# A change to a kernel

A Trainium2 kernel in raw Bass for eight cores. Each change is traced through the code before it is run; then its result is given, and at the end why.

## The inputs

From the reference program:

~~~python
D_MODEL = 1024
BATCH = 4
SEQ = 8192
DEPTH = 1
CHUNK = 64
MIX_WIDTH = D_MODEL
CONV_WIDTH = MIX_WIDTH // 2
CONV_GROUPS = 8
CONV_K = 3
GMLP_WIDTH = MIX_WIDTH - CONV_WIDTH
GMLP_HEADS = 8
GMLP_HEAD_DIM = GMLP_WIDTH // GMLP_HEADS
GMLP_BLOCK = 128
D_FF = 4 * D_MODEL
IN_PROJ = 3 * CONV_WIDTH + 2 * GMLP_WIDTH
EPS = 1e-6
kernel_name = "hybrid_conv_gmlp_parallel_block"
def setup_inputs(seed: int = 0) -> dict:
    key = jax.random.key(seed)
    ks = jax.random.split(key, 16)
    f32 = jnp.float32
    nrm = lambda k, shape, scale: (jax.random.normal(k, shape, f32) * scale)
    return {
        "x": jax.random.normal(ks[0], (BATCH, SEQ, D_MODEL), f32),
        "norm1_g": 1.0 + nrm(ks[1], (DEPTH, D_MODEL), 0.02),
        "w_in": nrm(ks[2], (DEPTH, D_MODEL, IN_PROJ), D_MODEL ** -0.5),
        "conv_w": nrm(ks[3], (DEPTH, CONV_WIDTH, CONV_K), CONV_K ** -0.5),
        "gmlp_ln_g": 1.0 + nrm(ks[4], (DEPTH, GMLP_WIDTH), 0.02),
        "gmlp_ln_b": nrm(ks[5], (DEPTH, GMLP_WIDTH), 0.02),
        "gmlp_ws": nrm(ks[6], (DEPTH, GMLP_HEADS, GMLP_BLOCK, GMLP_BLOCK), GMLP_BLOCK ** -0.5),
        "gmlp_bs": 1.0 + nrm(ks[7], (DEPTH, GMLP_HEADS, GMLP_BLOCK), 0.02),
        "out_norm_conv_g": 1.0 + nrm(ks[8], (DEPTH, CONV_WIDTH), 0.02),
        "out_norm_gmlp_g": 1.0 + nrm(ks[9], (DEPTH, GMLP_WIDTH), 0.02),
        "w_out": nrm(ks[10], (DEPTH, MIX_WIDTH, D_MODEL), MIX_WIDTH ** -0.5),
        "norm2_g": 1.0 + nrm(ks[11], (DEPTH, D_MODEL), 0.02),
        "w_up": nrm(ks[12], (DEPTH, D_MODEL, D_FF), D_MODEL ** -0.5),
        "w_down": nrm(ks[13], (DEPTH, D_FF, D_MODEL), D_FF ** -0.5),
        "final_g": 1.0 + nrm(ks[14], (D_MODEL,), 0.02),
    }
~~~

## The kernel

This version passes the check below. Parts that the changes do not touch are left out, as marked.

~~~python
import contextlib
import itertools
import numpy as np
import concourse.bass as bass
import concourse.mybir as mybir
from concourse.bass_utils import run_bass_kernel_spmd
F32 = mybir.dt.float32
BF16 = mybir.dt.bfloat16
ALU = mybir.AluOpType
AF = mybir.ActivationFunctionType
NCORES = 8
D = 1024
# ... lines 13 to 15 left out
MT = 512
NMT = TOK // MT
NGRP = NMT // 2
# ... lines 19 to 26 left out
        self.e = e
        self.had = {}
    def wait_ge(self, sem, value):
        if value > self.had.get(id(sem), 0):
            self.e.wait_ge(sem, value)
            self.had[id(sem)] = value
def step(work, n=1):
# ... lines 34 to 46 stand in the diff
        out[key] = (i, ad, n)
        ad += n - 1
    return out
def root_counts():
    order = []
# ... lines 52 to 59 stand in the diff
FAST = {(g, p) for g in range(NGRP) for p in range(3)}
FASTU = {(g, p) for g in range(NGRP) for p in (1, 2)}
MATS = ("B11", "B21", "T1", "T2", "T3", "B22", "T4")
PRODUCT = {"B11": "P1", "B21": "P2", "B22": "P3", "T4": "P4", "T1": "P5", "T2": "P6", "T3": "P7"}
T_ORDER = ("T1", "T3", "T2", "T4")
T_PIECES = (("", 0), ("u", 1), ("", 1), ("u", 2), ("", 2))
UNITS = 16
def ring_plan():
    place, held, count, at, old = {}, {}, [0] * UNITS, 0, [None] * UNITS
    for g in range(NGRP):
        names = [("V", 2), ("X", 2), ("CB", 4), ("U", 2), ("O", 4)]
        for p in range(4):
            names += [(("u" + m, p), 1) for m in MATS] if (g, p) in FASTU else [(("up", p), 4)]
            names += [((m, p), 1) for m in MATS] if (g, p) in FAST else [(("dn", p), 4)]
        for name, n in names:
            by_unit = g > 0 or name not in ("V", "X", "CB", "U") and name[0].lstrip("u") not in ("T1", "T3", "T4")
            units = []
            for i in range(n):
                u = (at + i) % UNITS
                count[u] += by_unit
                units.append((u, count[u]))
# ... lines 81 to 85 left out
def build_program():
# ... lines 87 to 103 left out
    ROOTS = root_counts()
    U = {}
    es = contextlib.ExitStack()
    with es:
        def sb(name, shape, dt):
            return es.enter_context(nc.sbuf_tensor(name, shape, dt))
        def sem(name):
            return es.enter_context(nc.semaphore(name))
        X = [sb(f"X{i}", [128, 8, MT], F32) for i in range(3)]
# ... lines 113 to 116 left out
        RS = [sb(f"RS{i}", [128, MT], F32) for i in range(2)]
        RSF = [sb(f"RSF{i}", [128, MT], F32) for i in range(2)]
# ... lines 119 to 138 left out
        LNR = sb("LNR", [128, 4], F32)
# ... lines 140 to 150 left out
        WSF = [RSF[i][:, :].rearrange("p (h i) -> p h i", h=4) for i in range(2)]
# ... lines 152 to 166 left out
        s_wq = {(n, j): sem(f"wq_landed_{n}{j}") for n in ("X", "CB", "U") for j in range(4 if n == "CB" else 2)}
# ... lines 168 to 178 left out
        s_sq = sem("squares")
# ... lines 180 to 186 left out
        s_vh = sem("v_normed")
        s_hh = sem("halo_normed")
        s_hr = sem("halo_rstd")
        s_hq = sem("halo_squared")
        s_ch = sem("halo_c")
        s_tap = sem("conv_tap")
# ... lines 193 to 198 stand in the diff
        s_tx = sem("tail_added")
        s_ts = sem("tail_squared")
        s_tf = sem("tail_scaled")
        s_dv = sem("dve_own")
        s_ac = sem("act_own")
        def pcol(base, k):
# ... lines 205 to 223 left out
        def at_value(m, p, fc):
            plain = [(h, pp) for h in range(NGRP) for pp in range(4) if (h, pp) not in FASTU]
            return 8 * plain.index((m // 2, p)) + fc + 1
        def root_unused(q, i):
            for (k, m), j in ROOTS.items():
                if j == i - 2 and k == "fn":
                    q.wait_ge(s_fn, 8 * m + 8)
                elif j == i - 2 and k[0] == "y":
                    q.wait_ge(s_yn[m % 2], yn_value(m, k[1], 3))
        def width(name):
            return 1024 if name in ("CB", "O") or name[0] in ("up", "dn") else 512
# ... lines 235 to 239 left out
        SM_PLAIN = (("S3", 0), ("S3", 1), ("S1", 0), ("S2", 0), ("S4", 0), ("S1", 1), ("S2", 1), ("S4", 1))
        SM_FAST = (("S1", 0), ("S2", 0), ("S3", 0), ("S4", 0), ("S1", 1), ("S2", 1), ("S3", 1), ("S4", 1))
        def sm_count(g, p, name, h):
            order = SM_FAST if (g, p) in FASTU else SM_PLAIN
            return 8 * sorted(FAST).index((g, p)) + order.index((name, h)) + 1
# ... lines 245 to 254 left out
        def last_read(g, name):
# ... lines 256 to 260 left out
            if name[0] in ("up", "dn"):
                return (name[0], b, name[1], 7)
            up = "u" if name[0][0] == "u" else ""
            return (up + PRODUCT[name[0].lstrip("u")], g, name[1], 3)
# ... lines 265 to 272 left out
        def _(e):
# ... lines 274 to 311 left out
            def stat(key, m):
                i, ad, n = SUMS[key, m]
                ps, done = take((key, m), SB)
                q.wait_ge(s_ad, ad + n - 1)
                ones = ONESE if n == 4 else ONESD
                e.matmul(ps[:, :], lhsT=ones[:, :], rhs=SSUM[i % 2][:, :], start=True, stop=True).then_inc(done, 1)
            def stat_le(m):
# ... lines 319 to 321 left out
                else:
                    src = SSUM[SUMS["n1", m][0] % 2]
# ... lines 324 to 338 left out
            def v_tile(m, ts, between=None):
                g, hm = m // 2, m % 2
                for t in ts:
                    if between:
                        between(t)
                    ps, done = take(("v", m, t))
                    for k in range(8):
                        wait_ht(m, False, k)
                        if g > 0:
                            wait_w(g, "V", k)
                        ins = e.matmul(ps[:, :], lhsT=HT[:, hm, k, t * 128:(t + 1) * 128], rhs=weight(g, "V", k, 0, 512),
                                       start=k == 0, stop=k == 7)
                    ins.then_inc(done, 1)
# ... lines 352 to 404 left out
            def out_proj(m, stats, early=0):
                split = []
                for dc in range(early):
                    split.append(take(("out", m, dc)))
                    out_part(m, dc, range(0, 4), *split[dc])
                for dc in range(8):
                    if dc in stats:
                        stats[dc]()
                    if dc < early:
                        out_part(m, dc, range(4, 8), *split[dc])
                    else:
                        out_part(m, dc, range(8), *take(("out", m, dc)))
            def up(m, p, stats=()):
                hm = m % 2
                for fc in range(8):
                    if fc in stats:
                        stats[fc]()
                    ps, done = take(("up", m, p, fc))
                    for k in range(8):
                        wait_w(m // 2, ("up", p), k)
                        wait_ht(m, True, k)
                        ins = e.matmul(ps[:, :], lhsT=weight(m // 2, ("up", p), k, fc * 128),
                                       rhs=HT[:, hm, k, :], start=k == 0, stop=k == 7)
                    ins.then_inc(done, 1)
            def down(m, p, close=False, stats=()):
                hm = m % 2
                def part(dc, ks, ps, done):
                    q.wait_ge(s_at[hm], at_value(m, p, ks[-1]))
                    project(ps[:, :], done, m // 2, ("dn", p), dc * 128, lambda k: ATY[:, hm * 8 + k, :], ks)
                two = []
                if close:
                    two = [take(("dn", m, p, dc)) for dc in range(2)]
                    for ks in (range(0, 6), range(6, 8)):
                        for dc in range(2):
                            part(dc, ks, *two[dc])
                for dc in range(len(two), 8):
                    if dc in stats:
                        stats[dc]()
                    part(dc, range(8), *take(("dn", m, p, dc)))
            def product(up, g, p, step, mat, j, rhs, ready, bank=None):
                ps, done = take((up + step, g, p, j), bank)
                for k in range(4):
                    ready(k)
                    wait_w(g, (up + mat, p), k)
                    ins = e.matmul(ps[:, :], lhsT=weight(g, (up + mat, p), k, 128 * j), rhs=rhs(k),
                                   start=bank is None and k == 0, stop=k == 3, skip_group_check=True)
                ins.then_inc(done, 1)
            def fast_up(g, p, stats=()):
                def scaled(h, lo):
                    return lambda k: q.wait_ge(s_hs[h], 8 * g + lo + k + 1)
                def summed(name):
                    return lambda k: q.wait_ge(s_us, us_count(g, name, k // 2))
                def s_rhs(name):
                    return lambda k: us(name, k // 2)[:, k % 2, :]
                def at(step, j):
                    return U["u" + step, g, p, j][0]
                for u, pair in enumerate(((0, 1), (2, 3))):
                    for j in pair:
                        product("u", g, p, "P1", "B11", j, lambda k: HT[:, 0, k, :], scaled(0, 0))
                        product("u", g, p, "P2", "B21", j, lambda k: HT[:, 0, 4 + k, :], scaled(0, 4))
                    for j in pair:
                        product("u", g, p, "P6", "T2", j, s_rhs("S2"), summed("S2"), at("P1", j))
                    if u in stats:
                        stats[u]()
                    for j in pair:
                        product("u", g, p, "P5", "T1", j, s_rhs("S1"), summed("S1"))
                        product("u", g, p, "P7", "T3", j, s_rhs("S3"), summed("S3"), at("P1", j))
                    for j in pair:
                        product("u", g, p, "P4", "T4", j, lambda k: HT[:, 1, 4 + k, :], scaled(1, 4), at("P1", j))
                        product("u", g, p, "P3", "B22", j, s_rhs("S4"), summed("S4"), at("P5", j))
            def fast_down(g, p):
                a, b = 2 * g, 2 * g + 1
                def acts(quad):
                    def ready(k):
                        if (g, p) in FASTU:
                            q.wait_ge(s_c[quad], quad_base(g, p) + k + 1)
                        else:
                            q.wait_ge(s_at[quad[0] == "2"], at_value((a, b)[quad[0] == "2"], p, k + 4 * (quad[1] == "2")))
                    return ready
                def summed(name):
                    return lambda k: q.wait_ge(s_sm, sm_count(g, p, name, k // 2))
                def at(step, j):
                    return U[step, g, p, j][0]
                for pair in ((0, 1), (2, 3)):
                    for j in pair:
                        product("", g, p, "P1", "B11", j, lambda k: ATY[:, k, :], acts("11"))
                    for j in pair:
                        product("", g, p, "P2", "B21", j, lambda k: ATY[:, 4 + k, :], acts("12"))
                    for j in pair:
                        product("", g, p, "P5", "T1", j, lambda k: SM[:, k, :], summed("S1"))
                        product("", g, p, "P6", "T2", j, lambda k: SM[:, 4 + k, :], summed("S2"), at("P1", j))
                    for j in pair:
                        product("", g, p, "P7", "T3", j, lambda k: SM[:, 8 + k, :], summed("S3"), at("P1", j))
                        product("", g, p, "P3", "B22", j, lambda k: SM[:, 12 + k, :], summed("S4"), at("P5", j))
                    for j in pair:
                        product("", g, p, "P4", "T4", j, lambda k: ATY[:, 12 + k, :], acts("22"), at("P1", j))
            q.wait_ge(s_cst, 1)
            warm(120, SB)
            ss = take(("n1", 0), SB)
# ... lines 504 to 533 left out
            v_tile(1, (3,))
            ss = take(("n1", 1), SB)
# ... lines 536 to 558 left out
            stat("ya", 0)
            conv_part(1, 2, "C")
            conv_part(1, 3, "C")
            stat("yb", 0)
            conv_part(1, 2, "B")
            conv_part(1, 3, "B")
            for c in range(4):
                su(1, c)
            for g in range(NGRP):
# ... lines 568 to 574 stand in the diff
                    for c in range(4):
                        if c == 1:
                            stat("n1", b)
                        if c == 3:
                            stat_le(b)
                        su(a, c)
                    v_tile(b, range(4), lambda t: stat("ya", a) if t == 2 else None)
                    for c in range(4):
                        for which in "CXB":
                            conv_part(b, c, which)
                            if c == 0 and which == "C":
                                stat("yb", a)
                    for c in range(4):
                        su(b, c)
                if g == 0:
# ... lines 590 to 600 stand in the diff
                up(a, 3)
                if last:
                    down(a, 3, close=True)
                else:
                    down(a, 3, close=True, stats={3: lambda: stat("n1", a + 2), 6: lambda: stat_le(a + 2)})
                up(b, 3, {2: lambda: stat("fn", a)})
                if not last:
                    down(b, 3, close=True)
            b = NMT - 1
            for hf in range(2):
                lo = hf * HM
                def tail_part(dc, ks, ps, done):
                    q.wait_ge(s_at[1], at_value(b, 3, ks[-1]))
                    project(ps[:, 0:HM], done, NGRP - 1, ("dn", 3), dc * 128, lambda k: ATY[:, 8 + k, lo:lo + HM], ks)
# ... lines 615 to 637 left out
        def _(e):
# ... lines 639 to 648 left out
            def read_before(key):
                b, n = U[key]
                q.wait_ge(free[b], n)
            def adds(key, m):
                i, ad, n = SUMS[key, m]
                acc = SACC[i % 2]
                for c in range(1, n):
                    j = ad + c - 1
                    if c == 1:
                        q.wait_ge(s_sf, i + 1)
                    q.wait_ge(s_sq, j + 1)
                    if c > 1:
                        q.wait_ge(s_ad, j)
                    if c < n - 1:
                        dst = acc
                    else:
                        dst = SSUM[i % 2]
                        before = [k for k, v in SUMS.items() if v[0] == i - 2]
                        for k in before:
                            b, u = U[("le", k[1]) if k[0] == "n1" else k]
                            q.wait_ge(full[b], u)
                        if i < 2:
                            b, u = U["le", i]
                            q.wait_ge(full[b], u)
                    e.tensor_tensor(out=dst[:, :], in0=acc[:, :], in1=SQF[j % 2][:, :], op=ALU.add).then_inc(s_ad, 1)
                    yield
            def y_root(m, which):
                ps, done = landed(("y" + which, m))
                r = RS[ROOTS["y" + which, m] % 2]
                root_unused(q, ROOTS["y" + which, m])
                e.scalar_tensor_tensor(out=r[:, :], in0=MS[m % 2][:, :], scalar=EPS, in1=ps[:, :], op0=ALU.mult,
                                       op1=ALU.add).then_inc(done, 1)
            def y_scale(m, which):
                src = ybuf(m, which)
                gb, eb = (GCONV, 0) if which == "a" else (GGM, 4)
                i = ROOTS["y" + which, m]
                for c in range(4):
                    q.wait_ge(s_rs, i + 1)
                    e.scalar_tensor_tensor(out=ATY[:, (m % 2) * 8 + eb + c, :], in0=src[:, c, :], scalar=pcol(gb, c),
# ... lines 688 to 698 stand in the diff
                v = ps[:, 0:4 * HW].rearrange("p (t j) -> p t j", t=4)
                if m > 1:
                    q.wait_ge(s_lnm, 2 * (m - 2) + 2)
                e.tensor_scalar(out=LNE[:, m % 2, :], in0=v[:, :, 0], scalar1=8.0 * EPS if m < 2 else EPS,
                                scalar2=EPS * EPS, op0=ALU.mult, op1=ALU.add).then_inc(done, 1)
            def v_variance_sums(m, u):
                ts = slice(2 * u, 2 * u + 2)
                q.wait_ge(s_lns, 8 * (m - 2) + 4 * u + 4)
                q.wait_ge(s_lnb, 2 * m - 2 + u + 1)
                w = mark(e.tensor_scalar(out=LNM[:, ts, 0], in0=LNS[:, 0, ts], scalar1=1.0 / 512.0, scalar2=None,
                                         op0=ALU.mult))
                q.wait_ge(s_dv, w)
                w = mark(e.tensor_tensor(out=LNS[:, 2, ts], in0=LNM[:, ts, 0], in1=LNM[:, ts, 0], op=ALU.mult))
                q.wait_ge(s_dv, w)
                mark(e.scalar_tensor_tensor(out=LNM[:, ts, 1], in0=LNS[:, 1, ts], scalar=1.0 / 512.0,
                                            in1=LNS[:, 2, ts], op0=ALU.mult, op1=ALU.subtract))
            def v_variance(m, u):
                ts = slice(2 * u, 2 * u + 2)
                q.wait_ge(s_dv, own[0])
                read_before(("le", m))
                e.tensor_tensor(out=LNM[:, ts, 1], in0=LNM[:, ts, 1], in1=LNE[:, m % 2, ts],
                                op=ALU.add).then_inc(s_lnm, 1)
            def v_bias(m, u):
                ts = slice(2 * u, 2 * u + 2)
                q.wait_ge(s_lnr, 2 * m + u + 1)
                e.scalar_tensor_tensor(out=LNB[:, ts], in0=LNM[:, ts, 0], scalar=-1.0, in1=LNR[:, ts], op0=ALU.mult,
                                       op1=ALU.mult).then_inc(s_lnb, 1)
# ... lines 726 to 741 left out
            def take_rl():
                i = rl[0]
                rl[0] = (i + 1) % 4
                if i in rl_read:
                    read_before(rl_read[i])
                return i
            def conv_c(m, c):
# ... lines 749 to 752 left out
                e.tensor_tensor(out=RL[i][:, :], in0=ps[:, :], in1=R2[m % 2][:, :], op=ALU.mult).then_inc(done, 1)
                return i
            def conv_x(m, c, i):
# ... lines 756 to 761 left out
                read_before(("C", m, c))
                e.tensor_tensor(out=zb[:, 2:2 + MT], in0=ps[:, :], in1=RL[i][:, :], op=ALU.mult).then_inc(done, 1)
                return z
            def conv_join(m, c, z):
# ... lines 766 to 769 left out
                read_before(("X", m, c))
                tail_of[c] = mark(e.tensor_copy(out=ZT[:, c, :], in_=zb[:, MT:MT + 2]))
                return w
            def conv_tap(m, c, z, t, w):
# ... lines 774 to 776 left out
                w = mark(e.scalar_tensor_tensor(out=y[:, c, :], in0=zb[:, t:t + MT], scalar=pcol(CW, 3 * c + t),
                                                in1=y[:, c, :], op0=ALU.mult, op1=ALU.add))
                if t == 0:
                    z_read.append(w)
# ... lines 781 to 783 left out
            def conv_b(m, c, w):
# ... lines 785 to 787 left out
                e.tensor_tensor(out=y[:, c, :], in0=ps[:, :], in1=y[:, c, :], op=ALU.mult).then_inc(done, 1)
# ... lines 789 to 807 left out
            def conv_pair(m, cs, work=(), n=0):
                ii = [conv_c(m, c) for c in cs]
                zz = [conv_x(m, c, i) for c, i in zip(cs, ii)]
                if m == 0:
# ... lines 812 to 815 left out
                    e.tensor_tensor(out=ZH[:, 2 * hc:2 * hc + 2, :], in0=v[:, :, HW:2 * HW], in1=CH[:, 2 * hc:2 * hc + 2, :],
                                    op=ALU.mult).then_inc(done, 1)
                    read_before(("hz", hc))
# ... lines 819 to 826 left out
            def su(m, c, work=(), n=0):
# ... lines 828 to 832 left out
                e.scalar_tensor_tensor(out=RL[i][:, :].rearrange("p (t i) -> p t i", t=4),
                                       in0=ps[:, :].rearrange("p (t i) -> p t i", t=4), scalar=pcol(GLN, c), in1=bias,
                                       op0=ALU.mult, op1=ALU.add).then_inc(done, 1)
                step(work, n and 1)
                ps, done = landed(("U", m, c))
                read_before(("S", m, c))
                e.tensor_tensor(out=y[:, c, :], in0=ps[:, :], in1=RL[i][:, :], op=ALU.mult).then_inc(done, 1)
                step(work, n - 1 if n else 0)
            added = {}
            def add_x(key, m, dc):
                ps, done = landed(key)
                if (m, dc) in added:
                    read_before(added[m, dc])
                added[m, dc] = key
                e.tensor_tensor(out=X[m % 3][:, dc, :], in0=ps[:, :], in1=X[m % 3][:, dc, :], op=ALU.add).then_inc(done, 1)
            def out_proj(m, work, n):
                for dc in range(8):
                    add_x(("out", m, dc), m, dc)
                    step(work, n)
            ups = [0]
            rl_last = {}
            def up(m, p, work=(), skip=0, ns=(1,) * 8):
                hm = m % 2
                for fc in range(8):
                    i = ups[0] % 4
                    ups[0] += 1
                    for sem_, value in rl_last.get(i, ()):
                        q.wait_ge(sem_, value)
                    if i in rl_read:
                        read_before(rl_read.pop(i))
                    ps, done = landed(("up", m, p, fc))
                    if p == 0:
                        q.wait_ge(s_rsf, m + 1)
                        e.scalar_tensor_tensor(out=RL[i][:, :], in0=ps[:, :], scalar=0.0, in1=RSF[hm][:, :], op0=ALU.max,
                                               op1=ALU.mult).then_inc(done, 1)
                    else:
                        e.tensor_scalar(out=RL[i][:, :], in0=ps[:, :], scalar1=0.0, scalar2=None,
                                        op0=ALU.max).then_inc(done, 1)
                    rl_last[i] = ((s_at[hm], at_value(m, p, fc)),)
                    if fc >= skip:
                        step(work, ns[fc])
            def scale_ht(m):
                hm, g = m % 2, m // 2
                for k in range(8):
                    q.wait_ge(s_rsf, m + 1)
                    landed(("up", m, 0, 7) if hm == 0 else ("U", m, 3))
                    read_before(("out", m, k))
                    e.scalar_tensor_tensor(out=HT[:, hm, k, :], in0=X[m % 3][:, k, :], scalar=pcol(G2, k),
                                           in1=RSF[hm][:, :], op0=ALU.mult, op1=ALU.mult).then_inc(s_hs[hm], 1)
                    yield
            def sum_ht(g, what):
                for name, h in what:
# ... lines 885 to 888 left out
                    landed(("up", 2 * g, 0, 7))
# ... lines 890 to 902 left out
            def fast_up(g, p, work=(), n=0):
                base = quad_base(g, p)
                def add(key, part, home, j):
                    ps, done = landed((key, g, p, j))
                    read_before((part, g, p, j))
                    e.tensor_tensor(out=home[:, :], in0=ps[:, :], in1=home[:, :], op=ALU.add).then_inc(done, 1)
                def finish(key, quad, home, j):
                    read_before((key, g, p, j))
                    bank, v = U["P4", g, p - 1, 3]
                    q.wait_ge(full[bank], v)
                    e.scalar_tensor_tensor(out=ATY[:, j + 4 * (quad == "12"), :], in0=home[:, :], scalar=0.0,
                                           in1=home[:, :], op0=ALU.max, op1=ALU.mult).then_inc(s_c[quad], 1)
                for u, pair in enumerate(((0, 1), (2, 3))):
# ... lines 916 to 921 left out
                    for j in pair:
                        add("uP5", "uP7", RSF[j % 2], j)
# ... lines 924 to 958 left out
            def sum_weights(up, p):
                def at(m):
                    u, n = PLACE[0, (up + m, p)][0]
                    if m in ("B11", "B21", "B22", "T2"):
                        q.wait_ge(s_un[u], 16 * n)
                    return RING[:, u, :]
                for m in T_ORDER:
                    name = (up + m, p)
                    was = HELD[0, name, 0]
                    if m != "T2" and was:
                        bank, n = U[last_read(*was)]
                        q.wait_ge(full[bank], n)
                        if is_sum(was[1]):
                            q.wait_ge(s_tsd[t_piece(was[1])], 64)
                    left, right = {"T1": ("T2", "B11"), "T3": ("B22", "T2"), "T2": ("B22", "T1"), "T4": ("B21", "T2")}[m]
                    in0, in1 = at(left), at(right)
                    if m in ("T2", "T4"):
                        q.wait_ge(s_tm, t_made(name) - 1)
                    out = RING[:, PLACE[0, name][0][0], :]
                    e.tensor_tensor(out=out, in0=in0, in1=in1, op=ALU.subtract).then_inc(s_tm, 1)
                    yield
            def acts_behind(g, ts):
                work = itertools.chain(scale_ht(2 * g), sum_ht(g, US_ORDER))
# ... lines 982 to 995 left out
            def fast_down(g, p, work=(), n=0):
                a, b = 2 * g, 2 * g + 1
                late = SM_FAST[4:8] if (g, p) in FASTU else SM_PLAIN[5:8]
                for u, pair in enumerate(((0, 1), (2, 3))):
                    for j in pair:
                        add_x(("P1", g, p, j), a, j)
                    if u == 0:
# ... lines 1003 to 1019 stand in the diff
                    if dc >= skip:
                        step(work)
            e.memset(ONESD[:, :], 1.0 / D)
            e.memset(ONESE[:, :], 1.0 / 512.0)
            e.memset(ONE1[:, :], 1.0)
            e.memset(EPST[:, :], EPS).then_inc(s_cst, 1)
# ... lines 1026 to 1029 left out
            def gain(m, k):
                q.wait_ge(s_x[m][k // 2], 16)
                e.tensor_scalar(out=HT[:, m, k, :], in0=X[m][:, k, :], scalar1=pcol(G1, k), scalar2=None,
                                op0=ALU.mult).then_inc(s_htd, 1)
# ... lines 1034 to 1063 left out
            def halo(k):
                q.wait_ge(s_hr, 1)
                e.scalar_tensor_tensor(out=HH[:, k, :], in0=XH[:, k, :], scalar=pcol(G1, k), in1=RSH, op0=ALU.mult,
                                       op1=ALU.mult).then_inc(s_hh, 1)
# ... lines 1068 to 1086 left out
            ya0 = adds("ya", 0)
# ... lines 1088 to 1096 left out
            for c in range(4):
                ps, done = landed(("bias",))
                ins = e.scalar_tensor_tensor(out=BIAS[:, c, :], in0=ps[:, 128 * c:128 * (c + 1)], scalar=pcol(BLN, c),
                                             in1=BIAS[:, c, :], op0=ALU.mult, op1=ALU.add)
# ... lines 1101 to 1105 left out
            read_before(("bias",))
# ... lines 1107 to 1111 left out
            yb0 = adds("yb", 0)
# ... lines 1113 to 1115 left out
            early = itertools.chain(y_scale(0, "a"), y_scale(0, "b"))
# ... lines 1117 to 1131 left out
            for g in range(NGRP):
                a, b = 2 * g, 2 * g + 1
                last = g == NGRP - 1
                if g > 0:
                    work = itertools.chain(adds("n1", b), adds("ya", a), adds("yb", a))
# ... lines 1137 to 1160 left out
                    work = itertools.chain(adds("ya", b), adds("yb", b))
# ... lines 1162 to 1169 left out
                if g == 0:
                    work = iter(())
# ... lines 1172 to 1178 left out
                work = y_scale(b, "a")
                step(work, 1)
                add_x(("out", a, 4), a, 4)
                step(work, 1)
                y_root(b, "b")
                add_x(("out", a, 5), a, 5)
                step(work, 2)
                add_x(("out", a, 6), a, 6)
                add_x(("out", a, 7), a, 7)
                step(y_scale(b, "b"), 4)
                work = itertools.chain(adds("n2", a), adds("n2", b))
                step(work, 4)
                for dc in range(8):
# ... lines 1192 to 1202 stand in the diff
                up(a, 3, work, 1)
                work = adds("fn", a)
                down(a, 3, work, 2)
                if not last:
# ... lines 1207 to 1213 stand in the diff
                ps, done = landed(("tl", hf, dc))
                read_before(added[b, dc])
                e.tensor_tensor(out=X[b % 3][:, dc, lo:hi], in0=ps[:, 0:HM], in1=X[b % 3][:, dc, lo:hi],
                                op=ALU.add).then_inc(done, 1)
            def tail_scale(hf, ks):
                lo, hi = hf * HM, (hf + 1) * HM
                for k in ks:
                    q.wait_ge(s_rs, ROOTS["t", hf] + 1)
                    read_before(("tl", hf, k))
                    e.scalar_tensor_tensor(out=X[b % 3][:, k, lo:hi], in0=X[b % 3][:, k, lo:hi], scalar=pcol(GF, k),
                                           in1=RS[ROOTS["t", hf] % 2][:, 0:HM], op0=ALU.mult, op1=ALU.mult).then_inc(s_tf, 1)
# ... lines 1225 to 1235 left out
        def _(e):
# ... lines 1237 to 1246 left out
            def read_before(key):
                b, n = U[key]
                q.wait_ge(free[b], n)
            def squares(key, m, src, made):
                i, ad, n = SUMS[key, m]
                for c in range(n):
                    made(c)
                    if c == 0:
                        dst = SACC[i % 2]
                        before = [v for v in SUMS.values() if v[0] == i - 2]
                        for v in before:
                            q.wait_ge(s_ad, v[1] + v[2] - 1)
                        done = s_sf
                    else:
                        j = ad + c - 1
                        dst = SQF[j % 2]
                        if j > 1:
                            q.wait_ge(s_ad, j - 1)
                        done = s_sq
                    e.activation(out=dst[:, :], in_=src[:, c, :], func=AF.Square).then_inc(done, 1)
                    yield
            def y_squares(m, which):
                return squares("y" + which, m, ybuf(m, which),
                               lambda c: read_before(("B" if which == "a" else "U", m, c)))
            def x_landed(m):
                return lambda c: q.wait_ge(s_x[m % 3][c // 2], x_value(m))
            def n1_root(m):
                hm = m % 2
                ps, done = landed(("n1", m))
                w = mark(e.activation(out=R2[hm][:, :], in_=ps[:, :], func=AF.Ln, bias=EPST[:, :], scale=1.0))
                if m < 2:
                    e.activation(out=SSUM[m][:, :], in_=ps[:, :], func=AF.Identity).then_inc(s_ss, 1)
                e.activation(out=MS[hm][:, :], in_=ps[:, :], func=AF.Identity, bias=EPST[:, :], scale=1.0).then_inc(done, 1)
                q.wait_ge(s_ac, w)
                e.activation(out=R2[hm][:, :], in_=R2[hm][:, :], func=AF.Exp, scale=-1.0).then_inc(s_r2, 1)
            def y_root(m, which):
                r = RS[ROOTS["y" + which, m] % 2]
                read_before(("y" + which, m))
                w = mark(e.activation(out=r[:, :], in_=r[:, :], func=AF.Ln))
# ... lines 1286 to 1300 stand in the diff
                e.activation(out=r[:, :], in_=r[:, :], func=AF.Exp, scale=-0.5).then_inc(s_rsf, 1)
            def gain(m, base, k):
                e.activation(out=HT[:, m % 2, k, :], in_=X[m % 3][:, k, :], func=AF.Identity,
                             scale=pcol(base, k)).then_inc(s_hta[m % 2], 1)
            def gains1(m):
                for k in range(8):
                    q.wait_ge(s_x[m % 3][k // 2], x_value(m))
                    landed(("up", m - 2, 3, 7))
                    gain(m, G1, k)
                    yield
            def gains2(m):
                for k in range(8):
                    landed(("U", m, 3))
                    read_before(("out", m, k))
                    gain(m, G2, k)
                    yield
            def v_root(m, u):
# ... lines 1318 to 1321 left out
                e.activation(out=LNR[:, ts], in_=LNR[:, ts], func=AF.Exp, scale=-0.5).then_inc(s_lnr, 1)
            def v_norm(m, t):
# ... lines 1324 to 1327 left out
                ins = e.activation(out=vhat(m)[:, t, :], in_=ps[:, :], func=AF.Identity, bias=LNB[:, t:t + 1],
                                   scale=LNR[:, t:t + 1])
# ... lines 1330 to 1343 left out
            def tap(m, c):
                read_before(("X", m, c))
                if m > 1:
                    q.wait_ge(s_yn[(m - 1) % 2], yn_value(m - 1, "a", c))
                e.activation(out=ybuf(m, "a")[:, c, :], in_=Z[zs[0] % 2][:, 2:2 + MT], func=AF.Identity,
                             scale=pcol(CW, 3 * c + 2)).then_inc(s_tap, 1)
# ... lines 1350 to 1352 left out
            def relu2(m, p, work=(), n=0, roots=None):
                hm = m % 2
                for fc in range(8):
# ... lines 1356 to 1359 left out
                    read_before(("up", m, p, fc))
                    if (m // 2, p - 1) in FAST:
                        landed(("P4", m // 2, p - 1, 3))
                    elif p > 0:
                        landed(("dn", m, p - 1, 7))
# ... lines 1365 to 1373 left out
            def relu2_own(m, p):
                hm = m % 2
                for fc in range(8):
                    i = ups[0] % 4
                    ups[0] += 1
                    ps, done = landed(("up", m, p, fc))
# ... lines 1380 to 1382 left out
                    read_before(("up", m, p, fc))
                    e.activation(out=ATY[:, hm * 8 + fc, :], in_=RL[i][:, :], func=AF.Square).then_inc(s_at[hm], 1)
                    last_read_of["RL", i] = (s_at[hm], at_value(m, p, fc))
            def fast_up(g, p, root=None):
# ... lines 1387 to 1400 left out
                def u3(j):
                    q.wait_ge(s_hs[j % 2], 8 * g + 8)
                    unread(("RSF", j % 2))
                    copy("uP7", RSF[j % 2], j)
                def c22(j):
                    read_before(("uP5", g, p, j))
                    w = mark(e.activation(out=RSF[j % 2][:, :], in_=RSF[j % 2][:, :], func=AF.Relu))
                    landed(("P4", g, p - 1, 3))
                    q.wait_ge(s_ac, w)
                    e.activation(out=ATY[:, 12 + j, :], in_=RSF[j % 2][:, :], func=AF.Square).then_inc(s_c["22"], 1)
                    last_read_of["RSF", j % 2] = (s_c["22"], base + j + 1)
                def c21(j):
# ... lines 1413 to 1415 left out
                    read_before(("uP4", g, p, j))
# ... lines 1417 to 1422 left out
                if root:
                    root()
# ... lines 1425 to 1445 left out
            def sq_pe(m, c):
                if m == 1:
                    if c < 7:
                        q.wait_ge(s_sp, c + 1)
                    else:
                        landed(("n1", 0))
# ... lines 1452 to 1469 left out
            e.activation(out=RSH, in_=ps[:, 0:HW], func=AF.Ln, bias=EPST[:, :], scale=1.0).then_inc(done, 1)
            read_before(("hn",))
            e.activation(out=RSH, in_=RSH, func=AF.Exp, scale=-0.5).then_inc(s_hr, 1)
# ... lines 1473 to 1499 left out
            def y_sq_pe(which, c):
                read_before(("B" if which == "a" else "U", 1, c))
                if which == "a":
                    landed(("S", 0, 3))
                else:
                    landed(("ya", 1))
# ... lines 1506 to 1516 left out
            for g in range(NGRP):
                a, b = 2 * g, 2 * g + 1
                last = g == NGRP - 1
                if g > 0:
                    w1 = gains1(b)
                    w2 = squares("n1", b, X[b % 3], x_landed(b))
# ... lines 1523 to 1526 left out
                    v_norm(a, 0)
                    v_norm(a, 1)
                    v_sums(a, 3)
                    step(w1, 2)
                    v_root(a, 1)
                    step(w2, 2)
# ... lines 1533 to 1538 stand in the diff
                    tap(a, 1)
                    step(w2, 2)
                    step(w1, 4)
                    step(w2, 2)
                    tap(a, 2)
                    ya, yb = y_squares(a, "a"), y_squares(a, "b")
                    step(ya, 2)
                    tap(a, 3)
                    step(ya, 1)
                    n1_root(b)
                    step(ya, 1)
                    step(yb, 2)
                    v_sums(b, 0)
                    step(yb, 1)
                    v_sums(b, 1)
                    step(yb, 1)
# ... lines 1555 to 1566 left out
                    ya, yb = y_squares(b, "a"), y_squares(b, "b")
                    step(ya, 1)
                    tap(b, 1)
                    tap(b, 2)
                    step(ya, 1)
                    tap(b, 3)
                    step(ya, 2)
                    step(yb, 4)
# ... lines 1575 to 1587 left out
                w2 = squares("n2", a, X[a % 3], lambda c: read_before(("out", a, c)))
                step(w2, 2)
                step(w1, 4)
                step(w2, 6)
                step(w1, 4)
                w2 = squares("n2", b, X[b % 3], lambda c: read_before(("out", b, c)))
                step(w2, 1)
                n2_root(a)
# ... lines 1596 to 1604 stand in the diff
                    w2 = squares("n1", a + 2, X[(a + 2) % 3], x_landed(a + 2))
                relu2(a, 3, w2, 2)
                w1 = gains1(a + 2) if not last else iter(())
                w2 = squares("fn", a, X[a % 3], lambda c: read_before(("dn", a, 3, c)))
                for c in range(8):
                    step(w2, 1)
                    step(w1, 1)
# ... lines 1612 to 1617 stand in the diff
                    read_before(("tl", hf, dc))
                    e.activation(out=VS[hf][:, dc, :], in_=X[b % 3][:, dc, hf * HM:(hf + 1) * HM],
                                 func=AF.Square).then_inc(s_ts, 1)
            def tail_root(hf):
                i = ROOTS["t", hf]
                root_unused(q, i)
                ps, done = landed(("ts", hf))
                e.activation(out=RS[i % 2][:, 0:HM], in_=ps[:, 0:HM], func=AF.Ln, bias=EPST[:, :], scale=1.0).then_inc(done, 1)
                read_before(("ts", hf))
                e.activation(out=RS[i % 2][:, 0:HM], in_=RS[i % 2][:, 0:HM], func=AF.Exp, scale=-0.5).then_inc(s_rs, 1)
# ... lines 1628 to 1633 left out
        def _(e):
# ... lines 1635 to 1656 left out
            def mats(g, p, up):
                for m in MATS:
                    name = (up + m, p)
# ... lines 1660 to 1663 left out
                    if m[0] == "B" or g == 0:
                        at = m if m != "T2" else "B12"
                        r0, c0 = 512 * (at[1] == "2"), 512 * (at[2] == "2")
                        if up:
# ... lines 1668 to 1680 left out
            for g in range(NGRP):
# ... lines 1682 to 1687 left out
                for p in range(4):
                    if (g, p) in FASTU:
                        mats(g, p, "u")
                    else:
                        piece(g, ("up", p), cut(w_up[:, 1024 * p:1024 * (p + 1)]))
                    if (g, p) in FAST:
                        mats(g, p, "")
                    else:
                        piece(g, ("dn", p), cut(w_down[1024 * p:1024 * (p + 1), :]))
        @block.sync
        def _(e):
# ... lines 1699 to 1706 left out
            def store_t(i):
                up, p = T_PIECES[i]
                for m in T_ORDER:
                    t = int(m[1]) - 1
                    q.wait_ge(s_tm, t_made((up + m, p)))
                    e.dma_start(out=tsum[i, :, 2048 * t:2048 * (t + 1)],
                                in_=RING[:, PLACE[0, (up + m, p)][0][0], :]).then_inc(s_tsd[i], 16)
            def store_x(m):
                dst = oT[m].rearrange("p (k t) -> p k t", k=8)
                for j in range(4):
                    q.wait_ge(s_fn, 8 * m + 2 * j + 2)
# ... lines 1718 to 1729 left out
            for g in range(NGRP):
                a, b = 2 * g, 2 * g + 1
                last = g == NGRP - 1
# ... lines 1733 to 1737 left out
                if not last:
# ... lines 1739 to 1748 left out
                if not last:
# ... lines 1750 to 1765 left out
def _host_inputs(inp):
# ... lines 1767 to 1794 left out
    for c in range(NCORES):
# ... lines 1796 to 1804 left out
        maps.append(m)
# ... lines 1806 to 1818 left out
~~~

## The check

Each version is built for the chip and then run in the instruction-level simulator with its race detector on. The run must end, and the outputs must be finite and agree with the reference within bounds. A version can fail by a data race, a semaphore race, a deadlock, NaN or inf, wrong values, a read of memory that it has not written, or a refusal by the build. The simulator fills memory that was never written with NaN and refuses most reads of bytes that still belong to an earlier tile. The race detector takes semaphore waits and drains, with what follows from them, as order. Queue order serves between TensorE's matmuls and transposes, except in the row-tile case below; on another engine it does not order a compute instruction's write after an earlier compute instruction's read, whatever the distance. It also counts as data races, when nothing orders them, two engines on one PSUM bank and 32-partition quadrant, reads included; two matmuls from different row tiles of one tiling mode into one bank and quadrant; and two Pool instructions in which different Q7 cores both read or both write the same 16 partitions, the cores being counted from each operand's start partition. A wait on an engine's compute instruction covers its earlier compute instructions. Most reads of SBUF or PSUM bytes last written under another tensor's name are refused, padding included.

## Change 1, to the kernel above

~~~diff
--- before.py
+++ after.py
@@ -34,13 +34,15 @@
     for _ in itertools.islice(work, n):
         pass
 def sum_counts():
-    order = [("ya", 0), ("yb", 0), ("n2", 0), ("n2", 1), ("n1", 2), ("fn", 0)]
+    order = [("ya", 0), ("yb", 0), ("n2", 0), ("n2", 1), ("n1", 2), ("fn", 0), ("fn", 1)]
     for g in range(1, NGRP):
         a, b = 2 * g, 2 * g + 1
-        order += [("n1", b), ("ya", a), ("yb", a), ("ya", b), ("yb", b), ("n2", a), ("n2", b), ("fn", a - 1)]
+        order += [("n1", b), ("ya", a), ("yb", a), ("ya", b), ("yb", b), ("n2", a), ("n2", b)]
         if g < NGRP - 1:
             order.append(("n1", a + 2))
         order.append(("fn", a))
+        if g < NGRP - 1:
+            order.append(("fn", b))
     out, ad = {}, 0
     for i, key in enumerate(order):
         n = 4 if key[0][0] == "y" else 8
@@ -52,8 +54,6 @@
     for g in range(NGRP):
         a, b = 2 * g, 2 * g + 1
         order += [("ya", a), ("yb", a), ("ya", b), ("yb", b)]
-        if g > 0:
-            order.append(("fn", a - 1))
         order.append(("fn", a))
     order += [("t", 0), ("t", 1)]
     return {key: i for i, key in enumerate(order)}
@@ -193,6 +193,7 @@
         s_wsr = sem("spatial_ready")
         s_rs = sem("root_done")
         s_rsf = sem("root2_done")
+        s_rfn = sem("root_fn_done")
         s_yn = [sem(f"yn_done{h}") for h in range(2)]
         s_at = [sem(f"at_done{h}") for h in range(2)]
         s_fn = sem("final_scaled")
@@ -568,7 +569,7 @@
                 a, b = 2 * g, 2 * g + 1
                 last = g == NGRP - 1
                 if g > 0:
-                    v_tile(a, range(4))
+                    v_tile(a, range(4), lambda t: stat("fn", a - 1) if t == 2 else None)
                     for c in range(4):
                         for which in "CXB":
                             conv_part(a, c, which)
@@ -590,11 +591,11 @@
                     out_proj(a, {1: lambda: y_stat_pe(b, "a"), 5: lambda: y_stat_pe(b, "b")}, 4)
                 else:
                     out_proj(a, {2: lambda: stat("ya", b), 5: lambda: stat("yb", b)})
-                out_proj(b, {4: lambda: stat("n2", a)}, 6)
-                up(a, 0, {2: lambda: stat("n2", b)})
+                out_proj(b, {6: lambda: stat("n2", a)}, 6)
+                up(a, 0, {4: lambda: stat("n2", b)})
                 up(b, 0)
                 fast_down(g, 0)
-                fast_up(g, 1, {0: lambda: stat("fn", a - 1)} if g > 0 else {})
+                fast_up(g, 1)
                 fast_down(g, 1)
                 fast_up(g, 2)
                 fast_down(g, 2)
@@ -688,11 +689,16 @@
                                            in1=RS[i % 2][:, :], op0=ALU.mult, op1=ALU.mult).then_inc(s_yn[m % 2], 1)
                     yield
             def final_scale(m):
-                i = ROOTS["fn", m]
                 for k in range(8):
-                    q.wait_ge(s_rs, i + 1)
+                    if m % 2 == 0:
+                        i = ROOTS["fn", m]
+                        q.wait_ge(s_rs, i + 1)
+                        root = RS[i % 2]
+                    else:
+                        q.wait_ge(s_rfn, m // 2 + 1)
+                        root = RSF[1]
                     e.scalar_tensor_tensor(out=X[m % 3][:, k, :], in0=X[m % 3][:, k, :], scalar=pcol(GF, k),
-                                           in1=RS[i % 2][:, :], op0=ALU.mult, op1=ALU.mult).then_inc(s_fn, 1)
+                                           in1=root[:, :], op0=ALU.mult, op1=ALU.mult).then_inc(s_fn, 1)
                     yield
             def ln_eps(m):
                 ps, done = landed(("le", m))
@@ -1003,17 +1009,18 @@
                         sum_acts(g, p, late)
                     for j in pair:
                         add_x(("P2", g, p, j), a, j)
-                        step(work, n)
+                        step(work, n * u)
                     for j in pair:
                         add_x(("P5", g, p, j), b, 4 + j)
                         add_x(("P6", g, p, j), a, 4 + j)
-                        step(work, n)
+                        step(work, n * u)
                     for j in pair:
                         add_x(("P7", g, p, j), b, 4 + j)
                         add_x(("P3", g, p, j), a, 4 + j)
-                        step(work, n)
+                        step(work, n * u)
                     for j in pair:
                         add_x(("P4", g, p, j), b, j)
+                        step(work, n)
             def down(m, p, work=(), skip=0):
                 for dc in range(8):
                     add_x(("dn", m, p, dc), m, dc)
@@ -1192,11 +1199,11 @@
                     add_x(("out", b, dc), b, dc)
                     step(work, (1, 1, 1, 0, 0, 1, 1, 1)[dc])
                 none = iter(())
-                up(a, 0, itertools.chain(work, scale_ht(b)), 0, (2, 2, 0, 2, 2, 2, 2, 0))
+                up(a, 0, itertools.chain(work, scale_ht(b)), 0, (1, 1, 1, 1, 0, 3, 3, 3))
                 left = acts_behind(g, sum_weights("", 0) if g == 0 else none)
-                fast_down(g, 0, itertools.chain(left, sum_weights("u", 1) if g == 0 else adds("fn", a - 1)), 1)
-                fast_up(g, 1, sum_weights("", 1) if g == 0 else none, 1)
-                fast_down(g, 1, sum_weights("u", 2) if g == 0 else final_scale(a - 1), 1)
+                fast_down(g, 0, itertools.chain(left, sum_weights("u", 1) if g == 0 else none), 1)
+                fast_up(g, 1, sum_weights("", 1) if g == 0 else final_scale(a - 1), 1 if g == 0 else 2)
+                fast_down(g, 1, sum_weights("u", 2) if g == 0 else none, 1)
                 fast_up(g, 2, sum_weights("", 2) if g == 0 else none, 1)
                 fast_down(g, 2)
                 work = adds("n1", a + 2) if not last else iter(())
@@ -1207,7 +1214,9 @@
                     ln_eps(a + 2)
                 up(b, 3, itertools.chain(work, final_scale(a)), 0, (1, 0, 0, 2, 1, 1, 2, 2))
                 if not last:
-                    down(b, 3)
+                    work = adds("fn", b)
+                    down(b, 3, work, 2)
+                    step(work, 7)
             b = NMT - 1
             def tail_add(hf, dc):
                 lo, hi = hf * HM, (hf + 1) * HM
@@ -1286,15 +1295,22 @@
                 q.wait_ge(s_ac, w)
                 e.activation(out=r[:, :], in_=r[:, :], func=AF.Exp, scale=-0.5).then_inc(s_rs, 1)
             def fn_root(m):
-                i = ROOTS["fn", m]
-                r = RS[i % 2]
-                root_unused(q, i)
+                if m % 2 == 0:
+                    i = ROOTS["fn", m]
+                    r = RS[i % 2]
+                    root_unused(q, i)
+                    ready = s_rs
+                else:
+                    r = RSF[1]
+                    ready = s_rfn
                 ps, done = landed(("fn", m))
                 e.activation(out=r[:, :], in_=ps[:, :], func=AF.Ln, bias=EPST[:, :], scale=1.0).then_inc(done, 1)
                 read_before(("fn", m))
-                e.activation(out=r[:, :], in_=r[:, :], func=AF.Exp, scale=-0.5).then_inc(s_rs, 1)
+                e.activation(out=r[:, :], in_=r[:, :], func=AF.Exp, scale=-0.5).then_inc(ready, 1)
             def n2_root(m):
                 r = RSF[m % 2]
+                if m % 2 == 1 and m > 2:
+                    q.wait_ge(s_fn, 8 * (m - 2) + 8)
                 ps, done = landed(("n2", m))
                 e.activation(out=r[:, :], in_=ps[:, :], func=AF.Ln, bias=EPST[:, :], scale=1.0).then_inc(done, 1)
                 read_before(("n2", m))
@@ -1533,6 +1549,7 @@
                     v_norm(a, 2)
                     v_norm(a, 3)
                     v_done()
+                    fn_root(a - 1)
                     tap(a, 0)
                     step(w2, 2)
                     step(w1, 2)
@@ -1596,9 +1613,7 @@
                 step(w2, 7)
                 relu2(a, 0, roots={2: lambda: n2_root(b)})
                 relu2_own(b, 0)
-                if g > 0:
-                    step(squares("fn", a - 1, X[(a - 1) % 3], lambda c: read_before(("dn", a - 1, 3, c))), 8)
-                fast_up(g, 1, (lambda: fn_root(a - 1)) if g > 0 else None)
+                fast_up(g, 1)
                 fast_up(g, 2)
                 w2 = iter(())
                 if not last:
@@ -1612,6 +1627,8 @@
                     if c == 2 and not last:
                         n1_root(a + 2)
                 relu2(b, 3, roots={2: lambda: fn_root(a)})
+                if not last:
+                    step(squares("fn", b, X[b % 3], lambda c: read_before(("dn", b, 3, c))), 8)
             b = NMT - 1
             def tail_squares(hf, dcs):
                 for dc in dcs:
~~~

### Trace

1. Hunks in order.
   - `sum_counts`: ("fn", b) moves from the middle of the next group to the end of its own group. Indices into SACC, SSUM and SQF, and s_ad counts, shift.
   - `root_counts`: odd "fn" keys leave the RS rotation.
   - New semaphore `s_rfn`.
   - PE, `v_tile(a, ...)`: `stat("fn", a - 1)` at t == 2.
   - PE: `stat("n2", a)` moves to dc 6 of `out_proj(b)`, `stat("n2", b)` to fc 4 of `up(a, 0)`. The stat in `fast_up(g, 1)` goes.
   - DVE `final_scale`: odd m waits `s_rfn` and reads RSF[1].
   - DVE `fast_down`: steps become `n * u`, with one more after the P4 adds.
   - DVE group body: new counts in `up(a, 0)`. `adds("fn", a - 1)` goes, and `final_scale(a - 1)` moves from `fast_down(g, 1)` to `fast_up(g, 1)`.
   - DVE `down(b, 3)`: carries `adds("fn", b)`.
   - ACT `fn_root`: odd m writes RSF[1] and increments `s_rfn`.
   - ACT `n2_root`: odd m > 2 waits `s_fn >= 8 * (m - 2) + 8`.
   - ACT group body: `fn_root(a - 1)` after `v_done()`. The squares of fn b come after `relu2(b, 3)`.

2. Sum order. For g = 0 the DVE runs adds n1 2 in `up(a, 3)`, adds fn 0 in `down(a, 3)`, then adds fn 1 in `down(b, 3)`. The list reads ("n1", 2), ("fn", 0), ("fn", 1), then ("n1", 3) of g = 1. The ACT takes squares fn 1 after `relu2(b, 3)` and before the next group. The orders agree.

3. Can `adds("fn", b)` in `down(b, 3, work, 2)` wait on an add that comes later on the DVE? The step starts at dc = 2, where c = 1 needs squares 0 and 1, that is dn adds 0 and 1. At dc = 7 it is c = 6, needing square 6, available. The seventh add follows in `step(work, 7)`. It closes on `if dc >= skip: step(work)`.

4. The n2 stats. The DVE has made 4 adds of n2 a before the `out_proj(b)` loop, and dc 0, 1, 2 bring them to 7. dc 5, 6, 7 make n2 b adds c = 1, 2, 3. The add at dc 5 needs ACT square 1 of n2 b, which lies behind `n2_root(a)` on the ACT. That root needs the PE's stat at dc 6, issued before the dc 6 part, and it needs only the seven finished n2 a adds. The PE reaches dc 6 without the blocked DVE step, apart from bank release by key order in lines not printed. The four remaining n2 b adds take `(1, 1, 1, 1, 0, ...)`, done at fc 0 to 3 of `up(a, 0)`; the stat at fc 4 comes after. This side has no visible cycle.

5. RSF[1] against its earlier accesses when `fn_root(1)` writes it in g = 1. Earlier uses are the DVE's `home` adds and the ACT's `c22` Square in `fast_up(0, 2)`. ACT queue order does not order this write after that read. However, `landed(("fn", m))` waits on the PE stat, which waits on all fn 1 adds, which wait on the ACT squares of fn 1. Those squares come after `c22` on the ACT, and the adds come after `fast_up(0, 2)` on the DVE. A wait on an engine's compute instruction covers its earlier compute instructions, so the chain orders the write. The operand is legal: RSF is an F32 SBUF tensor of [128, MT], like RS.

6. Who overwrites RSF[1] next? `n2_root(3)`, the Ln into `RSF[m % 2]`. The new line guards it: m = 3 gives `q.wait_ge(s_fn, 16)`. `s_fn` rises by 8 in each `final_scale`: `final_scale(0)` in `up(1, 3)` of g = 0 makes it 8, so 16 requires all of `final_scale(1)`. Against overwriting, the guard is right. The question is whether the DVE issues `final_scale(1)` early enough.

7. DVE order in g = 1 (a = 2, b = 3), as printed:
   - `up(a, 0, itertools.chain(work, scale_ht(b)), 0, (1, 1, 1, 1, 0, 3, 3, 3))`
   - `left = acts_behind(...)`, `fast_down(g, 0, ...)`
   - `fast_up(g, 1, ... final_scale(a - 1), ...)`

   In `up(2, 0)` the four n2 adds use fc 0 to 3. At fc 5 the step resumes into `scale_ht(3)`, whose first trip executes `q.wait_ge(s_rsf, m + 1)`, so s_rsf >= 4.

8. Who makes s_rsf 4? Each `n2_root` ends in `.then_inc(s_rsf, 1)`, and the roots run as m = 0, 1, 2, 3. The count 4 therefore needs `n2_root(3)`. On the ACT that is called by `relu2(a, 0, roots={2: lambda: n2_root(b)})`, and its first action is the wait for s_fn >= 16.

9. Could `final_scale(1)` have run before `up(2, 0)` in a line left out? Lines 1137 to 1160 and 1162 to 1169 precede it, but the diff does not alter them. Before the change the stat of fn 1 was issued by the PE in `fast_up(1, 1)`, and `final_scale(a - 1)` was consumed in `fast_down(1, 1)`. A copy in those earlier lines would have had to wait for a root not yet computable, and would have scaled X twice. So the one `final_scale(1)` is the printed one in `fast_up(1, 1)`. The generator does nothing until stepped there, and `s_fn` is incremented by no other printed line; `tail_scale` uses `s_tf`.

10. The cycle follows. The ACT sits in `n2_root(3)` until s_fn reaches 16. The DVE reaches that only in `fast_up(1, 1)`. The DVE sits in `scale_ht(3)` at fc 5 of `up(2, 0)` until s_rsf reaches 4, which only the blocked ACT gives. Could the DVE stop even earlier? `up(2, 0)` at fc 4 reuses RL slots and waits on `s_at` values from `relu2(2, 0)`, itself held up by the ACT. Either way the DVE cannot pass. For p == 0 the wait `s_rsf >= m + 1 = 3` for m = 2 is met by `n2_root(2)`, so that is not the obstacle.

11. Does the first group escape? `n2_root(1)` has m > 2 false, so g = 0 runs through. With BATCH * SEQ = 32768 tokens over 8 cores, TOK is 4096 on an even split and NMT = 8, NGRP = 4; g = 1 exists.

12. The remaining places. `final_scale(1)` on RSF[1] inside `fast_up(1, 1)` also follows `n2_root(3)`'s overwrite of RSF[1] in program terms, so without the guard it would not have read the fn root: guard and placement contradict each other. `fast_down`'s `n * u` leaves the first pair fewer steps, but the P4 line adds some; for n = 1 that is 6 + 4 = 10 steps. For g = 1 this lies behind the blocked point.

13. Weighing. Steps 2 to 5 show no data race in the moved sums and root. Steps 6 to 10 give a wait cycle between ACT and DVE, fixed in program order and certain on every schedule, at the second group's `n2_root(3)`. The forecast is that the run stops with the ACT waiting on s_fn and the DVE held behind s_rsf or s_at: a deadlock.

Verdict before the run: it deadlocks (chance of passing: 3 in 100).

### Result

The version deadlocked.

~~~text
DeadlockException: Deadlock detected!
simulate(): machine quiescent with 5 timeline(s) still parked — deadlock:
  Core 0: ACT waits for DVE, DVE waits for ACT.
  Core 0: ACT is stuck at I-12882 (EventSemaphore, just before kernel.py:1315): final_scaled (Sem220) is 8 and must be >= 16. DVE I-9691 (TensorScalarPtr, kernel.py:700) would add 1, but comes 146 instructions after I-9545, where DVE is stuck; 47 more instructions would add to it.
  Core 0: DVE is stuck at I-9545 (EventSemaphore, just before kernel.py:886): root2_done (Sem214) is 3 and must be >= 4. ACT I-12886 (Activation, kernel.py:1317) would add 1, but comes 4 instructions after I-12882, where ACT is stuck; 4 more instructions would add to it.
  Core 0: PE is stuck at I-2968 (EventSemaphore, just before kernel.py:427): ht_scaled1 (Sem187) is 8 and must be >= 9. DVE I-9547 (TensorScalarPtr, kernel.py:886) would add 1, but comes 2 instructions after I-9545, where DVE is stuck; 23 more instructions would add to it.
  Core 0: SP is stuck at I-14795 (EventSemaphore, just before kernel.py:1735): final_scaled (Sem220) is 8 and must be >= 10. DVE I-9691 (TensorScalarPtr, kernel.py:700) would add 1, but comes 146 instructions after I-9545, where DVE is stuck; 47 more instructions would add to it.
  Core 0: PL is stuck at I-14450 (EventSemaphore, just before kernel.py:1689): ps_full6 (Sem106) is 43 and must be >= 45. PE I-2983 (Matmult, kernel.py:427) would add 1, but comes 15 instructions after I-2968, where PE is stuck; 98 more instructions would add to it.
~~~

## Trying a fix

Steps 6 to 10 found this cycle. The ACT's final_scaled is 8 of 16 in `n2_root(3)`; the DVE's root2_done is 3 of 4 in `scale_ht(3)`, 146 instructions before `final_scale(1)`. Moving that scaling before `up(a, 0)` keeps the guard on RSF[1].

~~~diff
--- before.py
+++ after.py
@@ -1200,8 +1200,10 @@
                     step(work, (1, 1, 1, 0, 0, 1, 1, 1)[dc])
                 none = iter(())
+                if g > 0:
+                    step(final_scale(a - 1), 8)
                 up(a, 0, itertools.chain(work, scale_ht(b)), 0, (1, 1, 1, 1, 0, 3, 3, 3))
                 left = acts_behind(g, sum_weights("", 0) if g == 0 else none)
                 fast_down(g, 0, itertools.chain(left, sum_weights("u", 1) if g == 0 else none), 1)
-                fast_up(g, 1, sum_weights("", 1) if g == 0 else final_scale(a - 1), 1 if g == 0 else 2)
+                fast_up(g, 1, sum_weights("", 1) if g == 0 else none, 1)
                 fast_down(g, 1, sum_weights("u", 2) if g == 0 else none, 1)
                 fast_up(g, 2, sum_weights("", 2) if g == 0 else none, 1)
~~~

All eight scalings now precede `scale_ht(b)`. They need only `s_rfn`, whose `fn_root(a - 1)` the ACT issues before `n2_root(b)`, so s_fn reaches 16 and RSF[1] still holds the fn root. The order of s_fn counts is unchanged and X is ready. The risk is a second fault behind the blocked point, likely in the altered `fast_down` steps or the later groups' left-out waits; the first group's completion speaks against it. Chance of passing: 83 in 100.

The patched version passed the check.

The pass bears out the cause: with all eight `final_scale(a - 1)` trips before `up(a, 0)`, the guard is met and nothing further fails; the patched version was not run on a chip. The patch cures the fault and keeps the moved root, sums and guard. It gives up interleaving those scalings with the adds of `fast_up(g, 1)`. Chaining them between `work` and `scale_ht(b)` would be another place, not tried. It would need other step counts too: `(1, 1, 1, 1, 0, 3, 3, 3)` gives 13 steps, and the chain would hold 4 adds, 8 final scalings and 8 trips of `scale_ht(b)`, 20 in all. The forecast's fear about `fast_down` and left-out waits was a guess.

## Why change 1 failed

The rule comes from the code and the message: an in-order engine cannot reach an increment behind its own wait. Before the change the late place of `final_scale(a - 1)` was safe, because its root lay in RS under `root_unused`, and `n2_root` had no wait on `s_fn`.

A chip would hang too: these are real semaphore waits, and the Trainium skill's hang page lists an unsatisfiable set of waits as a cause.

The trace in hindsight. The forecast of a deadlock was right, and steps 6 to 10 decided it.

Steps 4, 9 and 11 leaned on left-out lines: bank release, a hidden `final_scale(1)`, and TOK. The result settles the last two. `final_scaled` still at 8 shows no earlier copy ran. One count plus 47 more is 48, six tiles of eight, m = 1 to 6; with `root2_done` reaching 3 + 1 + 4 = 8, NMT is 8.

Step 10's doubt also closes: DVE stood at the `root2_done` wait, not at `s_at`. Step 12's clash of guard and placement is the same fault, and the patched version lacks it. Its pass also shows that neither bank release nor the `n * u` steps of `fast_down` hid a second fault that the check can see.

To carry over. When a change reuses a buffer and adds a wait for its last reader, find where that reader is issued on its engine, and check that no earlier instruction there waits, directly or through another engine, on what the newly blocked engine has yet to signal.
